# A change to a kernel

A Trainium2 kernel in Tile for eight cores. Each change is traced through the code before it is run; then its result is given, and at the end why.

## The inputs

From the reference program:

~~~python
D_MODEL = 2048
BATCH = 1
SEQ = 256
DEPTH = 1
CHUNK = 64
Q_BLOCK = 128
MIX_WIDTH = D_MODEL
ATTN_WIDTH = MIX_WIDTH // 2
RET_WIDTH = MIX_WIDTH - ATTN_WIDTH
ATTN_HEADS = 8
HEAD_DIM = ATTN_WIDTH // ATTN_HEADS
KV_HEADS = 2
KV_WIDTH = KV_HEADS * HEAD_DIM
IDX_HEADS = 16
IDX_DIM = 64
TOPK_MAX = 256
RET_HEADS = 8
RET_DK = RET_WIDTH // RET_HEADS
RET_DV = RET_WIDTH // RET_HEADS
ROT_BASE = 10000.0
N_GROUPS = 4
EXPERTS_PER_GROUP = 8
N_EXPERTS = N_GROUPS * EXPERTS_PER_GROUP
TOP_EXPERTS = 2
EXPERT_FF = D_MODEL // 4
EPS = 1e-6
IN_SPLITS = (ATTN_WIDTH, KV_WIDTH, KV_WIDTH,
             IDX_HEADS * IDX_DIM, IDX_DIM, IDX_HEADS,
             RET_WIDTH, RET_WIDTH, RET_WIDTH, RET_WIDTH)
IN_WIDTH = sum(IN_SPLITS)
kernel_name = "hybrid_dsa_retention_hmoe"
_drawn_inputs = setup_float32
def setup_float32(seed: int = 0) -> dict:
    key = jax.random.key(0)
    ks = jax.random.split(key, 16)
    f32 = jnp.float32
    def nrm(k, shape, fan_in):
        return jax.random.normal(k, shape, f32) * (fan_in ** -0.5)
    def gain(k, shape):
        return 1.0 + 0.01 * jax.random.normal(k, shape, f32)
    return {
        "x": jax.random.normal(ks[0], (BATCH, SEQ, D_MODEL), f32),
        "norm1_g": gain(ks[1], (DEPTH, D_MODEL)),
        "w_in": nrm(ks[2], (DEPTH, D_MODEL, IN_WIDTH), D_MODEL),
        "q_norm_g": gain(ks[3], (DEPTH, HEAD_DIM)),
        "k_norm_g": gain(ks[4], (DEPTH, HEAD_DIM)),
        "idx_k_ln_w": gain(ks[5], (DEPTH, IDX_DIM)),
        "idx_k_ln_b": 0.01 * jax.random.normal(ks[6], (DEPTH, IDX_DIM), f32),
        "ret_norm_g": gain(ks[7], (DEPTH, RET_WIDTH)),
        "w_out": nrm(ks[8], (DEPTH, MIX_WIDTH, D_MODEL), MIX_WIDTH),
        "norm2_g": gain(ks[9], (DEPTH, D_MODEL)),
        "w_group": nrm(ks[10], (DEPTH, D_MODEL, N_GROUPS), D_MODEL),
        "w_router": nrm(ks[11], (DEPTH, N_GROUPS, D_MODEL, EXPERTS_PER_GROUP), D_MODEL),
        "w1": nrm(ks[12], (DEPTH, N_EXPERTS, D_MODEL, EXPERT_FF), D_MODEL),
        "w3": nrm(ks[13], (DEPTH, N_EXPERTS, D_MODEL, EXPERT_FF), D_MODEL),
        "w2": nrm(ks[14], (DEPTH, N_EXPERTS, EXPERT_FF, D_MODEL), EXPERT_FF),
    }
def setup_float32(seed=0):
    import zlib
    import numpy as np
    out = dict(_drawn_inputs(seed))
    spreads = {}
    factors = {'q_norm_g': 5.297,
     'k_norm_g': 6.074,
     'idx_k_ln_b': 4.309,
     'ret_norm_g': 4.447,
     'norm2_g': 3.047}
    for name, (base, spread) in spreads.items():
        noise = np.random.default_rng([zlib.crc32(name.encode()), seed]).standard_normal(out[name].shape)
        drawn = base * np.exp(spread * noise) if base else spread * noise
        out[name] = __import__('jax').numpy.asarray(drawn.astype(out[name].dtype))
    for name, factor in factors.items():
        out[name] = (out[name] * factor).astype(out[name].dtype)
    return out
def setup_inputs():
    return {k: jnp.asarray(v).astype(jnp.bfloat16) for k, v in setup_float32(0).items()}
~~~

## The kernel

This version passes the check below. Parts that the changes do not touch are left out, as marked.

~~~python
import ml_dtypes
import numpy as np
import concourse.bass as bass
from concourse import mybir
from concourse.replica_groups import get_cc_xor_peer_info
F32 = mybir.dt.float32
BF16 = mybir.dt.bfloat16
A = mybir.AluOpType
AF = mybir.ActivationFunctionType
AX = mybir.AxisListType
BF16_NP = ml_dtypes.bfloat16
GROUPS = [list(range(8))]
EPS = 1e-6
NEG = -1.0e30
DEPTH = 4
CAP = 32
def input_shard_spec():
    return {}
def _tables():
    half = 64
    inv = (1.0 / (np.float32(10000.0) ** np.linspace(0.0, 1.0, half, dtype=np.float32))).astype(np.float32)
    ang = (np.arange(256, dtype=np.float32)[:, None] * inv[None, :]).astype(np.float32)
    c, s = np.cos(ang.astype(np.float64)), np.sin(ang.astype(np.float64))
    rot = np.stack([c, s]).reshape(2, 2, 128, 64).transpose(2, 0, 1, 3).reshape(128, 256).astype(np.float32)
    lg = np.log1p(-np.exp2(-5.0 - np.arange(8)))
    core = []
    for r in range(8):
        half_of = np.zeros((128, 2), np.float32)
        half_of[:, r // 4] = 1.0
        vis = np.where(np.arange(4) <= r // 2, 0.0, NEG)
        vis = np.broadcast_to(vis, (128, 4))
        n = np.arange(256).reshape(2, 128).T
        gq = np.exp(lg[r] * n)
        gk = np.exp(-lg[r] * n) * 128.0 ** -0.5
        core.append(np.concatenate([half_of, vis, gq, gk], 1).astype(np.float32))
    return rot, np.stack(core)
C_ID, C_ONE, C_CAU, C_G4, C_IO, C_F32, C_UP, C_SS, C_SH = 0, 128, 256, 384, 512, 544, 544, 672, 736
K_SEL, K_VIS, K_GQ, K_GK, K_N = 0, 2, 6, 8, 10
def kernel(tc, ins, outs):
    nc = tc.nc
    V, S, PE, G = nc.vector, nc.scalar, nc.tensor, nc.gpsimd
    rot_np, core_np = _tables()
    rot_d = nc.inline_tensor(rot_np, "tab_rot")
    core_d = nc.inline_tensor(core_np, "tab_core")
    pid = nc.partition_id()
    x_d = ins["x"][0]
    win = ins["w_in"][0]
    wout_d = ins["w_out"][0]
    with tc.sbuf_pool(name="sb", bufs=1) as sb, tc.psum_pool(name="pp", bufs=6) as pp, tc.psum_pool(name="pq", bufs=1) as pq:
        def T(name, shape, dt, off):
            return sb.tile(shape, dt, name=name, offset=off)
        def PS(shape, dt=F32, own=None):
            if own is None:
                full = pp.tile([128, 512], F32, name="bank", tag="bank")
            else:
                full = pq.tile([128, 512], F32, name=own, tag=own)
            n = int(np.prod(shape[1:]))
            if dt == F32:
                ap = full[0:shape[0], 0:n]
            else:
                ap = full[:].bitcast(dt)[0:shape[0], 0:n]
            if len(shape) == 3:
                ap = ap.rearrange("p (a b) -> p a b", a=shape[1])
            elif len(shape) == 4:
                ap = ap.rearrange("p (a b c) -> p a b c", a=shape[1], b=shape[2])
            return ap
        WB = 16384
        W0 = 65152
        wt = []
        for e in range(4):
            where = [W0 + (3 * e + i) * WB for i in range(3)] if e < 3 else [None, W0, None]
            wt.append([T(f"w{i}_{e}", [128, 16, 512] if i < 2 else [128, 4, 2048], BF16, where[i]) if where[i] is not None else None for i in range(3)])
        w2c = T("w2c", [128, 8, 4, 256], BF16, W0 + WB)
        split = [T("w0_3a", [128, 8, 512], BF16, 9216), T("w0_3b", [128, 8, 512], BF16, 30720)]
        def wcols(e, i, a, b):
            if e == 3 and i == 0:
                return split[a // 8][:, a % 8:a % 8 + b - a, :]
            return wt[e][i][:, a:b, :]
        E2 = W0 + 2 * 3 * WB
        xth = T("xth", [128, 16, 256], BF16, E2)
        xtl = T("xtl", [128, 16, 256], BF16, E2 + 8192)
        wr = T("wr", [128, 16, 512], BF16, E2 + 16384)
        o = E2 + 2 * WB
        qi = T("qi", [128, 8, 64], F32, o)
        tqs = T("tqs", [128, 256], F32, o + 2048)
        kT = T("kT", [128, 2, 256], F32, o + 3072)
        kTs = T("kTs", [128, 512], F32, o + 5120)
        ikn = T("ikn", [128, 2, 128], F32, o + 7168)
        ikT = T("ikT", [128, 256], F32, o + 8192)
        rd = T("rd", [128, 4, 256], F32, o + 9216)
        sc = T("sc", [128, 256], F32, o + 13312)
        mb = T("mb", [128, 256], F32, o + 14336)
        m8 = T("m8", [128, 8], F32, o + 15360)
        cstb = T("cstb", [128, C_SH], BF16, 0)
        cst = T("cst", [128, C_F32], F32, 1472)
        csn = T("csn", [128, 256], F32, 3648)
        cor = T("cor", [128, K_N], F32, 5696)
        vecT = T("vecT", [128, 32], F32, 5984)
        wrt = T("wrt", [128, 2, 36], F32, 6112)
        st = T("st", [128, 64], F32, 6400)
        st2 = T("st2", [128, 64], F32, 6656)
        g2b = T("g2b", [128, 256], F32, 6912)
        vrw2 = T("vrw2", [8, 128], BF16, 8896)
        vrow = T("vrow", [32, 128], BF16, 7936)
        wrb = T("wrb", [128, 4, 2, 8], BF16, 8192)
        wgb = T("wgb", [128, 2, 4], BF16, 8320)
        g2r = T("g2r", [1, 256], BF16, 8352)
        g2p = T("g2p", [128, 2], BF16, 9152)
        wsel = T("wsel", [128, 4], F32, 8864)
        xt = T("xt", [128, 2, 2048], BF16, 9216)
        wk = T("wk", [128, 16, 80], BF16, 17408)
# ... lines 112 to 129 left out
        with nc.allow_low_precision("bf16 hi/lo pairs and expert activations"):
            V.memset(warm[:], 0.0)
            V.memset(cstb[:], 1.0)
            ident = cst[:, C_ID:C_ID + 128]
            ones = cst[:, C_ONE:C_ONE + 128]
            identb = cstb[:, C_ID:C_ID + 128]
            oneb, upb = cstb[:, C_ONE:C_ONE + 128], cstb[:, C_UP:C_UP + 128]
            ssb = cstb[:, C_SS:C_SS + 64]
            cau, g4 = cst[:, C_CAU:C_CAU + 128], cst[:, C_G4:C_G4 + 128]
            iota1 = cst[:, C_IO:C_IO + 32]
            G.affine_select(identb, oneb, [[1, 128]], A.is_equal, 0.0, base=0, channel_multiplier=-1)
            G.affine_select(upb, oneb, [[1, 128]], A.is_gt, 0.0, base=0, channel_multiplier=-1)
            G.affine_select(cau, oneb, [[1, 128]], A.is_ge, 0.0, base=0, channel_multiplier=-1)
            G.iota(iota1, [[1, 32]], base=1, channel_multiplier=0, allow_small_or_imprecise_dtypes=True)
            G.memset(ones, 1.0)
            G.tensor_copy(ident, identb)
            G.tensor_tensor(ssb, identb[:, 0:64], identb[:, 64:128], A.add)
            G.tensor_tensor(g4[:, 0:64], ident[:, 0:64], ident[:, 64:128], A.add)
            G.tensor_tensor(g4[:, 0:32], g4[:, 0:32], g4[:, 32:64], A.add)
            for i in range(1, 4):
                G.tensor_copy(g4[:, 32 * i:32 * i + 32], g4[:, 0:32])
            wps_ = PS([128, 512])
            for _ in range(12):
                PE.matmul(wps_, warm[:, 0:128], warm[:], start=True, stop=True)
            nc.sync.dma_start(out=xt[:, 0, :], in_=x_d[0:128, :])
            nc.sync.dma_start(out=vrow[0:16, :], in_=ins["norm1_g"][0].rearrange("(a b) -> a b", b=128))
            nc.sync.dma_start(out=xt[:, 1, :], in_=x_d[128:256, :])
            def load_cols(w, start, n):
                nc.sync.dma_start(out=w[:], in_=win[:, bass.ds(start, n)].rearrange("(j p) f -> p j f", p=128))
            stream = []
            small = [
                (cor[:], core_d[bass.ds(pid, 1), :, :].rearrange("o p f -> p (o f)")),
                (vrw2[2:3, :].rearrange("p (r d) -> p r d", r=2), ins["idx_k_ln_w"][:, :].unsqueeze(1).broadcast_to([1, 2, 64])),
                (vrw2[3:4, :].rearrange("p (r d) -> p r d", r=2), ins["idx_k_ln_b"][:, :].unsqueeze(1).broadcast_to([1, 2, 64])),
                (vrw2[0:1, :], ins["q_norm_g"][:, :]),
                (vrw2[1:2, :], ins["k_norm_g"][:, :]),
                (vrw2[4:5, :], ins["ret_norm_g"][:, bass.ds(pid * 128, 128)]),
                (csn[:], rot_d[:, :]),
                (g2p[:], ins["norm2_g"][0, bass.ds(pid * 256, 256)].rearrange("(p a) -> p a", a=2)),
                (g2r[:], ins["norm2_g"][:, bass.ds(pid * 256, 256)]),
                (wgb[:], ins["w_group"][0, bass.ds(pid * 256, 256), :].rearrange("(p a) g -> p a g", a=2)),
                (wrb[:], ins["w_router"][0, :, bass.ds(pid * 256, 256), :].rearrange("g (p a) e -> p g a e", a=2)),
            ]
            def load_small():
                if small:
                    out, in_ = small.pop(0)
                    nc.sync.dma_start(out=out, in_=in_)
            def put(out, in_):
                d = nc.sync.dma_start(out=out, in_=in_)
                if len(stream) >= DEPTH:
                    tc.add_manual_dep(d.ins, stream[-DEPTH].ins.name, mybir.DependencyInfo(mybir.DependencyClass.Sync, mybir.DependencyReason.DATA))
                stream.append(d)
                load_small()
# ... lines 183 to 188 left out
            for c in range(4):
                for h in range(2):
                    put(wr[:, 4 * c:4 * c + 4, 256 * h:256 * h + 256], win[512 * c:512 * c + 512, bass.ds((pid // 2) * 256 + (pid % 2) * 2048 + 2640 + 1024 * h, 256)].rearrange("(j p) f -> p j f", p=128))
            def load_expert(e, which=(0, 1, 2)):
                for i in which:
                    load_part(e, i)
            def load_part(e, i, chunks=range(8)):
                src = ins[("w1", "w3", "w2")[i]][0, bass.ds(pid * 4 + e, 1), :, :].rearrange("o (j p) f -> p (o j) f", p=128)
                for c in chunks:
                    if i < 2:
                        put(wcols(e, i, 2 * c, 2 * c + 2), src[:, 2 * c:2 * c + 2, :])
                    else:
                        n, f = c // 2, 2 * (c % 2)
                        put(wt[e][i][:, f:f + 2, 512 * n:512 * n + 512], src[:, f:f + 2, 512 * n:512 * n + 512])
            def load_w2c():
                for r in range(4):
                    put(w2c[:, r], ins["w2"][0, 4 * r + 3, :, bass.ds(pid * 256, 256)].rearrange("(j p) f -> p j f", p=128))
                last = ins["w2"][0, 16:32, :, bass.ds(pid * 256, 256)].rearrange("(r e) f c -> e f r c", e=4)
                for f in range(4):
                    put(w2c[:, 4:8, f, :], last[3, 128 * f:128 * f + 128])
            def keep_warm(n):
                fill = PS([128, 512])
                for _ in range(n):
                    PE.matmul(fill, cstb[:, 0:128], cstb[:, 128:640], start=True, stop=True)
            junk = T("junk", [128, 2048], BF16, 30720)
            S.preload_act_table_set("natural_log_exp_and_others")
            eps_t = st[:, 63:64]
            V.memset(eps_t, EPS)
            def rsqrt(out, in_, scale, refine=None):
                S.activation(out, in_, AF.Ln, bias=eps_t, scale=scale)
                S.activation(out, out, AF.Exp, scale=-0.5)
            def sigmoid(out, in_):
                S.activation(out, in_, AF.Exp, scale=-1.0)
                V.tensor_scalar(out, out, 1.0, 1.0e18, A.add, A.min)
                S.activation(out, out, AF.Ln)
                S.activation(out, out, AF.Exp, scale=-1.0)
            def late(i, anchor=None):
                tc.add_manual_dep(i.ins, (anchor or last_x).ins.name, mybir.DependencyInfo(mybir.DependencyClass.NoSync, mybir.DependencyReason.DATA))
            vps = PS([128, 16], BF16)
            PE.transpose(vps, vrow[0:16, :], identb[0:16, 0:16])
            V.tensor_copy(vecT[:, 0:16], vps)
            g1T, qg, kg, lnw, lnb, rg_ = vecT[:, 0:16], vecT[:, 16:17], vecT[:, 17:18], vecT[:, 18:19], vecT[:, 19:20], vecT[:, 20:21]
            S.activation(junk[:], xt[:, 0, :], AF.Square, accum_out=st[:, 0:1])
            for k in range(16):
                tp = PS([128, 256], BF16)
                for t in range(2):
                    PE.transpose(tp[:, 128 * t:128 * t + 128], xt[:, t, 128 * k:128 * k + 128], identb)
                last_h = S.activation(xth[:, k, :], tp, AF.Copy, scale=g1T[:, k:k + 1])
                last_x = V.scalar_tensor_tensor(xtl[:, k, :], tp, g1T[:, k:k + 1], xth[:, k, :], A.mult, A.subtract)
            late(S.activation(junk[:], xt[:, 1, :], AF.Square, accum_out=st[:, 1:2]), last_h)
            rsqrt(st[:, 2:4], st[:, 0:2], 1.0 / 2048)
            V.tensor_scalar(st[:, 4:6], st[:, 0:2], EPS / 2048, EPS * EPS, A.mult, A.add)
            rstd1 = [st[:, 2:3], st[:, 3:4]]
            def project(w, n, evac):
                ps = [PS([128, n]) for _ in range(2)]
                for k in range(16):
                    for t in range(2):
                        for h, xx in enumerate((xth, xtl)):
                            PE.matmul(ps[t], xx[:, k, 128 * t:128 * t + 128], w[:, k, :], start=(k == 0 and h == 0), stop=(k == 15 and h == 1))
                for t in range(2):
                    evac(t, ps[t])
            def ag(dst, src, pat):
                with tc.collective(replica_groups=GROUPS, alternate_barrier_sems=True, shared_outs=[dst], sems=1) as cc:
                    (sem,) = cc.sems
                    inc = cc.remote_dma_broadcast_einops(dst, src, remote_sem=sem, repeat=pat)
                    cc.wait_inc(sem, inc, acquire=[dst])
            def a2a(dst, src, pat):
                with tc.collective(replica_groups=GROUPS, alternate_barrier_sems=True, shared_outs=[dst], sems=1) as cc:
                    (sem,) = cc.sems
                    inc = cc.remote_dma_broadcast_einops(dst, src, remote_sem=sem, rearrange=pat)
                    cc.wait_inc(sem, inc, acquire=[dst])
            load_expert(0)
            def evacK(t, ps):
                S.activation(pjK[:, t, :], ps, AF.Copy, scale=rstd1[t])
            mid_engines = {mybir.EngineType.PE, mybir.EngineType.DVE, mybir.EngineType.Activation}
            def project_qi(b):
                ps = PS([128, 256])
                for k in range(16):
                    for h, xx in enumerate((xth, xtl)):
                        PE.matmul(ps, wqi[:, k, 128 * b:128 * b + 128], xx[:, k, :], start=(k == 0 and h == 0), stop=(k == 15 and h == 1))
                V.tensor_copy(qis[:, :, b, :], ps.rearrange("p (s q) -> p s q", s=8))
            project(wk, 80, evacK)
# ... lines 271 to 275 left out
            for c in range(4):
                put(wo[:, 4 * c:4 * c + 4, :], wo_src[:, 4 * c:4 * c + 4, :])
            load_expert(1)
            csq = T("csq", [128, 2, 2, 2, 64], F32, 13312)
            sel = T("sel", [128, 2, 32], F32, 51264)
            rep = T("rep", [128, 2, 4, 32], F32, o + 2048)
            rps = [PS([128, 512], own=f"rp{t}") for t in range(2)]
            ret_left = [(k, t, h) for t in range(2) for k in range(16) for h in range(2)]
            def ret_mm(n):
                for _ in range(min(n, len(ret_left))):
                    k, t, h = ret_left.pop(0)
                    PE.matmul(rps[t], (xth, xtl)[h][:, k, 128 * t:128 * t + 128], wr[:, k, :], start=(k == 0 and h == 0), stop=(k == 15 and h == 1), skip_group_check=True)
            bst = st2[:, 0:12].rearrange("p (t s) -> p t s", t=2)
            mv = st2[:, 12:16].rearrange("p (t s) -> p t s", t=2)
            vis = cor[:, K_VIS:K_VIS + 4]
            with tc.manual_schedule(engines=mid_engines):
                vps2 = PS([128, 5], BF16)
                PE.transpose(vps2, vrw2[0:5, :], identb[0:5, 0:5])
                V.tensor_copy(vecT[:, 16:21], vps2)
                for t in range(2):
                    V.tensor_scalar(sel[:, t, :], ident[:, bass.ds((pid % 4) * 32, 32)], cor[:, K_SEL + t:K_SEL + t + 1], None, A.mult)
                    V.tensor_copy(rep[:, t], sel[:, t].unsqueeze(1).broadcast_to([128, 4, 32]))
                    V.tensor_scalar(sele[:, t, :], sel[:, t, :], st[:, 4 + t:5 + t], None, A.mult)
                ret_mm(6)
                wps = PS([128, 16])
                for t in range(2):
                    PE.matmul(wps, rep[:, t].rearrange("p a b -> p (a b)"), recvK[:, t, 624:640], start=(t == 0), stop=(t == 1))
                for t in range(2):
                    V.bn_stats(bst[:, t], recvK[:, t, 560:624])
                    V.bn_aggr(mv[:, t], bst[:, t])
                rsqrt(st2[:, 16:18], mv[:, :, 1], 1.0)
                V.tensor_scalar(st2[:, 28:30], mv[:, :, 1], EPS, None, A.add)
                for p4 in range(4):
                    src = wps[32 * p4:32 * p4 + 32, :].rearrange("p (h q o) -> p q o h", h=2, q=4, o=2)[:, p4]
                    V.tensor_scalar(wsel[32 * p4:32 * p4 + 32, :].rearrange("p (o h) -> p o h", o=2), src, 1.0 / 32.0, None, A.mult)
                V.tensor_tensor(st2[:, 30:32], st2[:, 16:18], st2[:, 16:18], A.mult)
                V.tensor_tensor(st2[:, 30:32], st2[:, 30:32], st2[:, 28:30], A.mult)
                V.tensor_scalar(st2[:, 30:32], st2[:, 30:32], -0.5, 1.5, A.mult, A.add)
                V.tensor_tensor(st2[:, 16:18], st2[:, 16:18], st2[:, 30:32], A.mult)
                S.copy(kvc[:].rearrange("p t (r c) -> p t r c", r=7), recvK[:].rearrange("p t (r c) -> p t r c", r=8)[:, :, 0:7, 0:74])
                eps_ = PS([128, 32])
                for t in range(2):
                    PE.matmul(eps_, ones, sele[:, t, :], start=(t == 0), stop=(t == 1))
                ret_mm(6)
                kps = PS([128, 256])
                for t in range(2):
                    for d in range(2):
                        V.tensor_scalar(ikn[:, t, 64 * d:64 * d + 64], recvK[:, t, 560:624], mv[:, t, 0:1], st2[:, 16 + t:17 + t], A.subtract, A.mult)
                    PE.transpose(kps[:, 128 * t:128 * t + 128], ikn[:, t, :], ident)
                V.tensor_scalar(ikT[:], kps, lnw, lnb, A.mult, A.add)
                V.tensor_copy(eB[:], eps_)
                ktp = PS([128, 2, 256])
# ... lines 328 to 336 left out
                S.activation(ktsf, ktpf, AF.Square)
                S.copy(ktf, ktpf)
                for od in range(2):
                    for hf in range(2):
# ... lines 341 to 343 left out
                nk = PS([128, 512])
                PE.matmul(nk, ones, ktsf, start=True, stop=True)
                sps = PS([128, 256])
                for i in range(4):
# ... lines 348 to 352 left out
                nq = PS([128, 256])
                PE.matmul(nq, ones, tqsf, start=True, stop=True)
                V.tensor_tensor(sc[:].rearrange("p (c k) -> p c k", c=4), sps.rearrange("p (c k) -> p c k", c=4), vis.unsqueeze(2).broadcast_to([128, 4, 64]), A.add)
                for r in range(8):
                    V.max(m8[:], sc[:])
                    V.match_replace(sc[:], m8[:], sc[:], -3.0e38)
                V.tensor_scalar(mb[:], sc[:], -2.0e38, NEG, A.is_gt, A.mult)
                V.scalar_tensor_tensor(tqsf.rearrange("p (a b) -> p a b", a=8), nq.rearrange("p (a b) -> p a b", a=8), 1.0 / 128, eB[:].unsqueeze(1).broadcast_to([128, 8, 32]), A.mult, A.add)
                S.activation(tqsf, tqsf, AF.Ln)
                S.activation(tqsf, tqsf, AF.Exp, scale=-0.5)
# ... lines 363 to 369 left out
                def evac_ret(t):
                    src = rps[t].rearrange("p (k h f) -> p k h f", k=2, h=2)
                    V.tensor_scalar(rsrc[:, t, :, :], src[:, :, bass.ds((pid + 1) % 2, 1), :].rearrange("p k o f -> p k (o f)"), rstd1[t], None, A.mult)
                    S.activation(rbuf[:, 0, t, :, :], src[:, :, bass.ds(pid % 2, 1), :].rearrange("p k o f -> p k (o f)"), AF.Copy, scale=rstd1[t])
                evac_ret(0)
                sm = T("sm", [128, 2, 256], F32, o + 5120)
                V.scalar_tensor_tensor(sm[:], sp, 128.0 ** -0.5, mb[:].unsqueeze(1).broadcast_to([128, 2, 256]), A.mult, A.add)
                V.tensor_reduce(st2[:, 20:22], sm[:], AX.X, A.max, negate=True)
                pr = T("pr", [128, 2, 256], F32, o + 9216)
                for g in range(2):
                    S.activation(pr[:, g, :], sm[:, g, :], AF.Exp, bias=st2[:, 20 + g:21 + g], accum_out=st2[:, 22 + g:23 + g])
                V.reciprocal(st2[:, 24:26], st2[:, 22:24])
                for g in range(2):
                    V.tensor_scalar(pr[:, g, :], pr[:, g, :], st2[:, 24 + g:25 + g], None, A.mult)
                for i in range(2):
                    for t in range(2):
                        V.tensor_scalar(csq[:, i, :, t, :], csn[:].rearrange("p (c t d) -> p c t d", c=2, t=2)[:, :, t, :], cor[:, K_GQ + 2 * i + t:K_GQ + 2 * i + t + 1], None, A.mult)
                evac_ret(1)
                ptp = PS([128, 2, 2, 128])
                for kt in range(2):
                    for g in range(2):
                        PE.transpose(ptp[:, kt, g, :], pr[:, g, 128 * kt:128 * kt + 128], ident)
                pT = T("pT", [128, 2, 2, 128], F32, o + 11264)
                S.copy(pT[:], ptp)
                ops = PS([128, 2, 128])
                for g in range(2):
                    for kt in range(2):
                        PE.matmul(ops[:, g, :], kvc[:, kt, 256 + 128 * g:384 + 128 * g], pT[:, kt, g, :], start=(kt == 0), stop=(kt == 1))
                opf = ops.rearrange("p a b -> p (a b)")
                S.copy(sA[:, 0, :], opf)
                V.tensor_tensor(sA[:, 1, :], opf, sA[:, 0, :], A.subtract)
            theirs = rbuf[:, 1].rearrange("p t k f -> p (t k f)")
            with tc.collective(replica_groups=GROUPS, alternate_barrier_sems=True, shared_outs=[theirs], sems=1) as cc:
# ... lines 403 to 416 left out
            with tc.manual_schedule(engines=mid_engines):
                def mine(ti):
                    return rbuf[:, bass.ds((pid + ti // 2) % 2, 1), :, ti % 2, :].rearrange("p o t c -> p (o t) c")
                rth = T("rth", [128, 2, 128], F32, 27648 + 512)
                S.activation(rth[:], mine(3), AF.Exp, scale=-1.0)
                rqk = T("rqk", [128, 2, 256], F32, 32768)
                rot = [[a.rearrange("p t (h d) -> p t h d", h=2) for a in (mine(i), ro1[:, i], ro2[:, i])] for i in range(2)]
                for i, (rv, r1, r2) in enumerate(rot):
                    V.tensor_tensor(r1, rv, csq[:, i, 0].unsqueeze(2).broadcast_to([128, 2, 2, 64]), A.mult)
                    V.tensor_tensor(r2, rv, csq[:, i, 1].unsqueeze(2).broadcast_to([128, 2, 2, 64]), A.mult)
                S.copy(rr[:, 0], mine(2))
                for i, (rv, r1, r2) in enumerate(rot):
                    for h in range(2):
                        V.tensor_tensor(r1[:, :, h, :], r1[:, :, h, :], r2[:, :, 1 - h, :], A.subtract if h == 0 else A.add)
                    rtp = PS([128, 256])
                    for t in range(2):
                        PE.transpose(rtp[:, 128 * t:128 * t + 128], ro1[:, i, t, :], ident)
                    S.copy(rqk[:, i, :], rtp)
                V.tensor_scalar(rth[:], rth[:], 1.0, 1.0e18, A.add, A.min)
                S.activation(rth[:], rth[:], AF.Ln)
                S.activation(rth[:], rth[:], AF.Exp, scale=-1.0)
# ... lines 438 to 442 left out
                V.tensor_tensor(inn[:, 0:128], inp[0][:, 0:128], cau, A.mult)
                S.copy(inn[:, 128:256], inp[0][:, 128:256])
                V.tensor_tensor(inn[:, 256:384], inp[1], cau, A.mult)
                gps = PS([128, 256])
                PE.matmul(gps, cstb[0:1, C_ONE:C_ONE + 128], g2r[:], start=True, stop=True)
                V.tensor_tensor(wrt[:, :, 0:4], wgb[:], g2p[:].unsqueeze(2).broadcast_to([128, 2, 4]), A.mult)
                V.tensor_tensor(wrt[:, :, 4:36].rearrange("p a (g e) -> p a g e", g=4), wrb[:].rearrange("p g a e -> p a g e"), g2p[:].unsqueeze(2).unsqueeze(2).broadcast_to([128, 2, 4, 8]), A.mult)
                V.tensor_copy(g2b[:], gps)
                rop = PS([128, 2, 128])
                PE.matmul(rop[:, 0, :], inn[:, 0:128], rr[:, 0, 0, :], start=True, stop=True)
                PE.matmul(rop[:, 1, :], inn[:, 128:256], rr[:, 0, 0, :], start=True, stop=False)
                PE.matmul(rop[:, 1, :], inn[:, 256:384], rr[:, 0, 1, :], start=False, stop=True)
                rsq = T("rsq", [128, 2, 128], F32, 36864)
# ... lines 456 to 485 left out
            with tc.manual_schedule(engines=mid_engines):
                left = [(t, r, l) for t in range(2) for r in range(8) for l in range(2)]
                def out_mm(n):
                    for _ in range(n):
                        t, r, l = left.pop(0)
                        PE.matmul(mps[t], rD[:, r, l, 128 * t:128 * t + 128], wo[:, 8 + r, :], start=False, stop=(r == 7 and l == 1), skip_group_check=True)
                xtp = [PS([128, 2, 128]) for _ in range(2)]
                lps = PS([128, 2, 36])
                def gain(t):
                    V.tensor_tensor(x2[:, t, :], mps[t], xsl[:, t, :], A.add)
                    S.activation(junk2[:], x2[:, t, :], AF.Square, accum_out=Lp[:, t, 36:37])
                def turn(t):
                    for d in range(2):
                        PE.transpose(xtp[t][:, d, :], x2[:, t, :].rearrange("p (c a) -> p a c", a=2)[:, d, :], ident)
                    S.copy(xg2T[:, t, :], xtp[t].rearrange("p d c -> p (d c)"))
                def logits(t):
                    for d in range(2):
                        PE.matmul(lps[:, t, :], xg2T[:, t, 128 * d:128 * d + 128], wrt[:, d, :], start=(d == 0), stop=(d == 1))
# ... lines 504 to 590 left out
            def s1_mm(e):
                pa = PS([128, 512])
                for k in range(8):
                    for kh in range(2):
                        for w in range(2):
                            j = 2 * kh + w
                            PE.matmul(pa[32 * j:32 * j + 32, :], XgT[:, 8 * kh + k, 32 * e:32 * e + 32], wcols(e, w, 8 * kh + k, 8 * kh + k + 1)[:, 0, :], start=(k == 0), stop=(k == 7), tile_position=(0, 32 * j))
                S.copy(ab[e % 2][:], pa)
            def s1_act(e):
                i = e % 2
                pt = PS([128, 4, 64])
                for f in range(4):
                    PE.matmul(pt[:, f, :], ab[i][:, 128 * f:128 * f + 128], ssb, start=True, stop=True)
                V.tensor_copy(tb[i][:], pt[:, :, 32:64])
                sigmoid(th[i][:], pt[:, :, 0:32])
                V.tensor_tensor(tb[i][:], tb[i][:], pt[:, :, 0:32], A.mult)
                V.tensor_tensor(mid[e][:], th[i][:], tb[i][:], A.mult)
            def stage2(Y, ns):
                for n in ns:
                    py = PS([96, 512])
                    for f in range(4):
                        for e in range(3):
                            PE.matmul(py[32 * e:32 * e + 32, :], mid[e][:, f, :], wt[e][2][:, f, 512 * n:512 * n + 512], start=(f == 0), stop=(f == 3), tile_position=(0, 32 * e))
                    if n % 2:
                        S.copy(Y[:, 512 * n:512 * n + 512], py)
                    else:
                        V.tensor_copy(Y[:, 512 * n:512 * n + 512], py)
            CG = T("CG", [128, 2, 32, 32], BF16, 47104)
            for t in range(2):
                V.tensor_tensor(CG[:, t], posm[:, t, :].unsqueeze(2).broadcast_to([128, 32, 32]), iota1.unsqueeze(1).broadcast_to([128, 32, 32]), A.is_equal)
                G.tensor_tensor(CG[:, t], CG[:, t], comb[:, t, :].unsqueeze(2).broadcast_to([128, 32, 32]), A.mult)
            CG3 = T("CG3", [128, 2, 8, 32], BF16, 51712)
            for t in range(2):
                G.tensor_copy(CG3[:, t], CG[:, t].rearrange("p (r e) s -> p r e s", r=8)[:, :, 3, :])
            B = W0 + 3 * WB
# ... lines 626 to 632 left out
            with tc.manual_schedule(engines=mid_engines):
                s1_mm(2)
                s1_act(1)
            recvM = T("recvM", [128, 8, 4, 32], BF16, B + 8192)
            Yc = T("Yc", [128, 2, 256], BF16, B + 12288)
            CT3 = T("CT3", [128, 2, 256], BF16, B + 14336)
            recvY = T("recvY", [96, 8, 256], BF16, B + 20480)
            CT = T("CT", [96, 8, 256], BF16, 21504)
            def transposed(dst, n, src):
                for h in range(4):
                    cp = PS([n, 2, 256], BF16)
                    for r in range(2):
                        for t in range(2):
                            PE.transpose(cp[:, r, 128 * t:128 * t + 128], src(2 * h + r, t), identb)
                    S.copy(dst[:, 2 * h:2 * h + 2, :], cp)
            with tc.manual_schedule(engines=mid_engines):
                s1_act(2)
                transposed(CT, 96, lambda r, t: CG[:, t, 4 * r:4 * r + 3, :].rearrange("p e s -> p (e s)"))
                Y = T("Y", [96, 2048], BF16, 47104)
                stage2(Y, range(3))
            fp = [PS([128, 256], own=f"rp{t}") for t in range(2)]
            with tc.collective(replica_groups=GROUPS, alternate_barrier_sems=True, shared_outs=[recvY[:], recvM[:]], sems=2) as cc:
                sy, sm_ = cc.sems
                with tc.manual_schedule(engines=mid_engines):
                    cp = PS([128, 2, 256], BF16)
                    for g in range(2):
                        for t in range(2):
                            PE.transpose(cp[:, g, 128 * t:128 * t + 128], CG3[:, t, 4 * g:4 * g + 4, :].rearrange("p e s -> p (e s)"), identb)
                    S.copy(CT3[:], cp)
                    s1_mm(3)
                    s1_act(3)
                    stage2(Y, range(3, 4))
                    keep_warm(9)
                im = cc.remote_dma_broadcast_einops(recvM[:].rearrange("p r f s -> p r (f s)"), mid[3][:].rearrange("p f s -> p (f s)"), remote_sem=sm_, repeat="R p f -> S p R f")
                iy = cc.remote_dma_broadcast_einops(recvY[:], Y[:].rearrange("p (s c) -> p s c", s=8), remote_sem=sy, rearrange="R p S c -> S p R c")
                cc.wait_inc(sy, iy, acquire=[recvY[:]])
                cc.wait_inc(sm_, im, acquire=[recvM[:]])
            def share(g, f):
                for j in range(4):
                    PE.matmul(py[g][32 * j:32 * j + 32, :], recvM[:, 4 * g + j, f, :], w2c[:, 4 * g + j, f, :], start=(f == 0), stop=(f == 3), tile_position=(0, 32 * j))
            def settle(g):
                S.copy(Yc[:, g, :], py[g])
            with tc.manual_schedule(engines=mid_engines):
                py = [PS([128, 256]) for _ in range(2)]
                for f in range(4):
                    share(0, f)
                settle(0)
                for t in range(2):
                    for r in range(8):
                        PE.matmul(fp[t], CT[:, r, 128 * t:128 * t + 128], recvY[:, r, :], start=(r == 0), stop=False, skip_group_check=True)
                for t in range(2):
                    PE.matmul(fp[t], CT3[:, 0, 128 * t:128 * t + 128], Yc[:, 0, :], start=False, stop=False, skip_group_check=True)
                for f in range(3):
                    share(1, f)
                share(1, 3)
                settle(1)
            recvF = [T(f"recvF{t}", [128, 2048], BF16, B + 4096 * t) for t in range(2)]
            with tc.collective(replica_groups=GROUPS, alternate_barrier_sems=True, shared_outs=[recvF[0][:], recvF[1][:]], sems=2) as cc:
                incs = []
                for t in range(2):
                    PE.matmul(fp[t], CT3[:, 1, 128 * t:128 * t + 128], Yc[:, 1, :], start=False, stop=True, skip_group_check=True)
                    V.tensor_tensor(fin[:, t, :], fp[t], x2[:, t, :], A.add)
                    incs.append(cc.remote_dma_broadcast_einops(recvF[t][:], fin[:, t, :], remote_sem=cc.sems[t], repeat="R p c -> S p (R c)"))
                for t in range(2):
                    cc.wait_inc(cc.sems[t], incs[t], acquire=[recvF[t][:]])
            for t in range(2):
                eng = nc.sync if t == 0 else S
                eng.dma_start(out=outs[0][0, 128 * t:128 * t + 128, :], in_=recvF[t][:])
            INT_OK = "a count of at most 256 tokens"
            most = nc.values_load(cnt[0:1, 0:1], min_val=0, max_val=256, skip_runtime_bounds_check_because=INT_OK)
            with tc.If(most > CAP):
                FX = T("FX", [128, 2, 2048], BF16, W0)
                FT = T("FT", [128, 16, 256], BF16, W0 + 8192)
                fw = [T(f"fw{i}", [128, 16, 512] if i < 2 else [128, 4, 2048], BF16, W0 + (WB, 2 * WB, 6 * WB)[i]) for i in range(3)]
                acc = T("acc", [128, 2, 2048], F32, W0 + 5 * WB)
                outb = T("outb", [128, 2, 2048], BF16, W0 + 7 * WB)
# ... lines 709 to 712 left out
                oc = T("oc", [128, 2], F32, 13568)
                V.tensor_scalar(ow[:], posm[:], float(CAP), None, A.is_gt)
                V.tensor_tensor(ow[:], ow[:], comb[:], A.mult)
                for t in range(2):
                    V.tensor_scalar(FX[:, t, :], recvX[:, t, :], rt[:, t:t + 1], None, A.mult)
                    V.tensor_copy(acc[:, t, :], recvF[t][:])
                for k in range(16):
                    tp = PS([128, 256], BF16)
                    for t in range(2):
                        PE.transpose(tp[:, 128 * t:128 * t + 128], FX[:, t, 128 * k:128 * k + 128], identb)
                    S.copy(FT[:, k, :], tp)
                with tc.For_i(0, 32) as e:
                    n_e = nc.values_load(cnt[0:1, bass.ds(e + 1, 1)], min_val=0, max_val=256, skip_runtime_bounds_check_because=INT_OK)
                    with tc.If(n_e > CAP):
# ... lines 727 to 730 left out
                        for t in range(2):
# ... lines 732 to 735 left out
                            S.activation(sg[:], hp[0], AF.Exp, scale=-1.0)
                            V.tensor_scalar(sg[:], sg[:], 1.0, None, A.add)
                            V.reciprocal(sg[:], sg[:])
                            V.tensor_tensor(sg[:], sg[:], hp[0], A.mult)
                            V.tensor_tensor(sg[:], sg[:], hp[1], A.mult)
                            V.tensor_scalar(fm[:], sg[:], oc[:, t:t + 1], None, A.mult)
                            tp = PS([128, 4, 128], BF16)
                            for f in range(4):
                                PE.transpose(tp[:, f, :], fm[:, 128 * f:128 * f + 128], identb)
                            V.tensor_copy(fmT[:], tp)
                            for n in range(4):
                                yp = PS([128, 512])
                                for f in range(4):
                                    PE.matmul(yp, fmT[:, f, :], fw[2][:, f, 512 * n:512 * n + 512], start=(f == 0), stop=(f == 3))
                                V.tensor_tensor(acc[:, t, 512 * n:512 * n + 512], acc[:, t, 512 * n:512 * n + 512], yp, A.add)
                for t in range(2):
                    S.copy(outb[:, t, :], acc[:, t, :])
                    nc.sync.dma_start(out=outs[0][0, 128 * t:128 * t + 128, :], in_=outb[:, t, :])
~~~

## The check

Each version is built for the chip and then run in the instruction-level simulator with its race detector on. The run must end, and the outputs must be finite and agree with the reference within bounds. A version can fail by a data race, a semaphore race, a deadlock, NaN or inf, wrong values, a read of memory that it has not written, or a refusal by the build. The simulator fills memory that was never written with NaN and refuses most reads of bytes that still belong to an earlier tile. Tile gives a tile its slot at its first write; tiles of one tag take their slots in the order in which the code first writes them, while other ready work may be reordered; a deadlock over slots is found when the kernel is built. The race detector takes semaphore waits and drains, with what follows from them, as order. Queue order serves between TensorE's matmuls and transposes, except in the row-tile case below; on another engine it does not order a compute instruction's write after an earlier compute instruction's read, whatever the distance. It also counts as data races, when nothing orders them, two engines on one PSUM bank and 32-partition quadrant, reads included; two matmuls from different row tiles of one tiling mode into one bank and quadrant; and two Pool instructions in which different Q7 cores both read or both write the same 16 partitions, the cores being counted from each operand's start partition. A wait on an engine's compute instruction covers its earlier compute instructions. Most reads of SBUF or PSUM bytes last written under another tensor's name are refused, padding included.

## Change 1, to the kernel above

~~~diff
--- before.py
+++ after.py
@@ -21,7 +21,8 @@
     inv = (1.0 / (np.float32(10000.0) ** np.linspace(0.0, 1.0, half, dtype=np.float32))).astype(np.float32)
     ang = (np.arange(256, dtype=np.float32)[:, None] * inv[None, :]).astype(np.float32)
     c, s = np.cos(ang.astype(np.float64)), np.sin(ang.astype(np.float64))
-    rot = np.stack([c, s]).reshape(2, 2, 128, 64).transpose(2, 0, 1, 3).reshape(128, 256).astype(np.float32)
+    rot = np.concatenate([c[:128], s[:128]], 1).astype(np.float32)
+    turn = np.concatenate([c[128:129], s[128:129]], 1).astype(np.float32)
     lg = np.log1p(-np.exp2(-5.0 - np.arange(8)))
     core = []
     for r in range(8):
@@ -33,13 +34,14 @@
         gq = np.exp(lg[r] * n)
         gk = np.exp(-lg[r] * n) * 128.0 ** -0.5
         core.append(np.concatenate([half_of, vis, gq, gk], 1).astype(np.float32))
-    return rot, np.stack(core)
+    return rot, turn, np.stack(core)
 C_ID, C_ONE, C_CAU, C_G4, C_IO, C_F32, C_UP, C_SS, C_SH = 0, 128, 256, 384, 512, 544, 544, 672, 736
 K_SEL, K_VIS, K_GQ, K_GK, K_N = 0, 2, 6, 8, 10
 def kernel(tc, ins, outs):
     nc = tc.nc
     V, S, PE, G = nc.vector, nc.scalar, nc.tensor, nc.gpsimd
-    rot_np, core_np = _tables()
+    rot_np, turn_np, core_np = _tables()
+    turn_d = nc.inline_tensor(turn_np, "tab_turn")
     rot_d = nc.inline_tensor(rot_np, "tab_rot")
     core_d = nc.inline_tensor(core_np, "tab_core")
     pid = nc.partition_id()
@@ -93,7 +95,9 @@
         m8 = T("m8", [128, 8], F32, o + 15360)
         cstb = T("cstb", [128, C_SH], BF16, 0)
         cst = T("cst", [128, C_F32], F32, 1472)
-        csn = T("csn", [128, 256], F32, 3648)
+        csn = T("csn", [128, 2, 2, 64], F32, 3648)
+        rotr = T("rotr", [1, 128], F32, 5760)
+        rotm = T("rotm", [128, 2, 2, 64], F32, o + 14336)
         cor = T("cor", [128, K_N], F32, 5696)
         vecT = T("vecT", [128, 32], F32, 5984)
         wrt = T("wrt", [128, 2, 36], F32, 6112)
@@ -164,7 +168,8 @@
                 (vrw2[0:1, :], ins["q_norm_g"][:, :]),
                 (vrw2[1:2, :], ins["k_norm_g"][:, :]),
                 (vrw2[4:5, :], ins["ret_norm_g"][:, bass.ds(pid * 128, 128)]),
-                (csn[:], rot_d[:, :]),
+                (csn[:, 0], rot_d[:, :].rearrange("p (c d) -> p c d", c=2)),
+                (rotr[:], turn_d[:, :]),
                 (g2p[:], ins["norm2_g"][0, bass.ds(pid * 256, 256)].rearrange("(p a) -> p a", a=2)),
                 (g2r[:], ins["norm2_g"][:, bass.ds(pid * 256, 256)]),
                 (wgb[:], ins["w_group"][0, bass.ds(pid * 256, 256), :].rearrange("(p a) g -> p a g", a=2)),
@@ -204,8 +209,10 @@
                 for r in range(4):
                     put(w2c[:, r], ins["w2"][0, 4 * r + 3, :, bass.ds(pid * 256, 256)].rearrange("(j p) f -> p j f", p=128))
                 last = ins["w2"][0, 16:32, :, bass.ds(pid * 256, 256)].rearrange("(r e) f c -> e f r c", e=4)
-                for f in range(4):
+                for f in range(3):
                     put(w2c[:, 4:8, f, :], last[3, 128 * f:128 * f + 128])
+                for h in range(2):
+                    put(w2c[:, 4 + 2 * h:6 + 2 * h, 3, :], last[3, 384:512, 2 * h:2 * h + 2])
             def keep_warm(n):
                 fill = PS([128, 512])
                 for _ in range(n):
@@ -297,6 +304,12 @@
                     V.tensor_copy(rep[:, t], sel[:, t].unsqueeze(1).broadcast_to([128, 4, 32]))
                     V.tensor_scalar(sele[:, t, :], sel[:, t, :], st[:, 4 + t:5 + t], None, A.mult)
                 ret_mm(6)
+                bps = PS([128, 2, 64])
+                PE.matmul(bps.rearrange("p c d -> p (c d)"), ones[0:1, :], rotr[:], start=True, stop=True)
+                for i in range(2):
+                    V.tensor_tensor(rotm[:, i], csn[:, 0], bps[:, i:i + 1, :].broadcast_to([128, 2, 64]), A.mult)
+                V.tensor_tensor(csn[:, 1, 0, :], rotm[:, 0, 0, :], rotm[:, 1, 1, :], A.subtract)
+                V.tensor_tensor(csn[:, 1, 1, :], rotm[:, 0, 1, :], rotm[:, 1, 0, :], A.add)
                 wps = PS([128, 16])
                 for t in range(2):
                     PE.matmul(wps, rep[:, t].rearrange("p a b -> p (a b)"), recvK[:, t, 624:640], start=(t == 0), stop=(t == 1))
@@ -383,7 +396,7 @@
                     V.tensor_scalar(pr[:, g, :], pr[:, g, :], st2[:, 24 + g:25 + g], None, A.mult)
                 for i in range(2):
                     for t in range(2):
-                        V.tensor_scalar(csq[:, i, :, t, :], csn[:].rearrange("p (c t d) -> p c t d", c=2, t=2)[:, :, t, :], cor[:, K_GQ + 2 * i + t:K_GQ + 2 * i + t + 1], None, A.mult)
+                        V.tensor_scalar(csq[:, i, :, t, :], csn[:, t], cor[:, K_GQ + 2 * i + t:K_GQ + 2 * i + t + 1], None, A.mult)
                 evac_ret(1)
                 ptp = PS([128, 2, 2, 128])
                 for kt in range(2):
@@ -669,7 +682,7 @@
                 cc.wait_inc(sm_, im, acquire=[recvM[:]])
             def share(g, f):
                 for j in range(4):
-                    PE.matmul(py[g][32 * j:32 * j + 32, :], recvM[:, 4 * g + j, f, :], w2c[:, 4 * g + j, f, :], start=(f == 0), stop=(f == 3), tile_position=(0, 32 * j))
+                    PE.matmul(py[g][32 * j:32 * j + 32, :], recvM[:, 4 * g + j, f, :], w2c[:, 4 * g + j, f, :], start=(f == 0), stop=(f == 3 - g), tile_position=(0, 32 * j))
             def settle(g):
                 S.copy(Yc[:, g, :], py[g])
             with tc.manual_schedule(engines=mid_engines):
@@ -677,20 +690,39 @@
                 for f in range(4):
                     share(0, f)
                 settle(0)
-                for t in range(2):
+                MT = T("MT", [128, 128], BF16, B + 13312)
+                PT = T("PT", [128, 4, 256], BF16, B + 10240)
+                mtp = PS([128, 128], BF16)
+                V.tensor_copy(PT[:, 0, 0:128].rearrange("p (r s) -> p r s", r=4), recvM[:, 4:8, 3, :])
+                PE.transpose(mtp, PT[:, 0, 0:128], identb)
+                V.tensor_copy(MT[:], mtp)
+                def earlier(t):
                     for r in range(8):
                         PE.matmul(fp[t], CT[:, r, 128 * t:128 * t + 128], recvY[:, r, :], start=(r == 0), stop=False, skip_group_check=True)
+                def latest(t, h, stop=False):
+                    for r in (2 * h, 2 * h + 1):
+                        PE.matmul(fp[t], PT[:, r, 128 * t:128 * t + 128], w2c[:, 4 + r, 3, :], start=False, stop=(stop and r == 2 * h + 1), skip_group_check=True)
+                earlier(0)
+                for h in range(2):
+                    pt_ = PS([128, 2, 256])
+                    for r in (2 * h, 2 * h + 1):
+                        PE.matmul(pt_[:, r % 2, :], MT[32 * r:32 * r + 32, :], CT3[32 * r:32 * r + 32, 1, :], start=True, stop=True, tile_position=(32 * r, 0))
+                    (S.copy if h == 0 else V.tensor_copy)(PT[:, 2 * h:2 * h + 2, :], pt_)
+                earlier(1)
                 for t in range(2):
                     PE.matmul(fp[t], CT3[:, 0, 128 * t:128 * t + 128], Yc[:, 0, :], start=False, stop=False, skip_group_check=True)
                 for f in range(3):
                     share(1, f)
-                share(1, 3)
                 settle(1)
+                for t in range(2):
+                    latest(t, 0)
+                for t in range(2):
+                    PE.matmul(fp[t], CT3[:, 1, 128 * t:128 * t + 128], Yc[:, 1, :], start=False, stop=False, skip_group_check=True)
             recvF = [T(f"recvF{t}", [128, 2048], BF16, B + 4096 * t) for t in range(2)]
             with tc.collective(replica_groups=GROUPS, alternate_barrier_sems=True, shared_outs=[recvF[0][:], recvF[1][:]], sems=2) as cc:
                 incs = []
                 for t in range(2):
-                    PE.matmul(fp[t], CT3[:, 1, 128 * t:128 * t + 128], Yc[:, 1, :], start=False, stop=True, skip_group_check=True)
+                    latest(t, 1, stop=True)
                     V.tensor_tensor(fin[:, t, :], fp[t], x2[:, t, :], A.add)
                     incs.append(cc.remote_dma_broadcast_einops(recvF[t][:], fin[:, t, :], remote_sem=cc.sems[t], repeat="R p c -> S p (R c)"))
                 for t in range(2):
~~~

### Trace

1. Hunks in order.
 - `_tables`: `rot` becomes [128,128] (cos, sin of rows 0 to 127); `turn` is [1,128], row 128.
 - `kernel` unpacks three tables and adds `turn_d`.
 - Tiles: `csn` is reshaped to [128,2,2,64]; `rotr` [1,128] F32 is added at 5760, and `rotm` [128,2,2,64] F32 at `o + 14336`.
 - `small`: the `csn` DMA now writes only `csn[:, 0]`, and a `rotr` DMA is added as index 7 of 12.
 - `load_w2c`: the f=3 load is split into two halves.
 - First mid block: a one-row matmul into a new "bank" tile `bps`, then four Vector operations that fill `csn[:, 1]`.
 - `csq` reads `csn[:, t]`.
 - `share`: `stop` comes at f=2 for g=1.
 - Last mid block: `MT`, `PT`, `mtp`, two `pt_` banks and row-tiled matmuls; `latest` adds to `fp`.

2. Are the rotated angles right? The angle is linear in position, so row 128+n is row n turned by row 128. `rotm[:, 0]` is (c·c128, s·c128) and `rotm[:, 1]` is (c·s128, s·s128). `csn[:, 1, 0, :]` is c·c128 − s·s128, and `csn[:, 1, 1, :]` is s·c128 + c·s128. Both identities hold. `csn[:, t]` is [128,2,64], matching `csq[:, i, :, t, :]`.

3. Sizes of the new first-block tiles. `csn` is 256·4 = 1024 bytes, 3648 to 4672, unchanged. `rotm` is 1024 bytes at `o + 14336`, exactly the bytes of `mb`. Its readers are the two `csn[:, 1]` operations, which stand before `V.tensor_scalar(mb[:], ...)`, so in code order `mb` comes after the last use.

4. Does `rotr` fit its gap? `cor` is 10·4 = 40 bytes at 5696, padded to 5760. `vecT` begins at 5984, so the gap is 224 bytes. `rotr` has 128·4 = 512 bytes per partition and spans 5760 to 6272. `vecT` spans 5984 to 6112 and `wrt` spans 6112 to 6400. Thus `rotr` covers all of `vecT` and 160 bytes of `wrt`. A one-partition shape does not escape this: partition 0 is used by all three tiles.

5. Which overlapping tile is written first in code order? Every `put` ends in `load_small()`, which pops one entry. The printed `wr` loop makes 4·2 = 8 puts: trip 1 pops at least index 0 (`cor`), trip 7 at least index 6 (`csn`), and trip 8 at least index 7, `(rotr[:], turn_d[:, :])`. Hidden lines 183 to 188 can only make it earlier. The first write of `vecT`, `V.tensor_copy(vecT[:, 0:16], vps)`, stands after that loop. So `rotr` owns the bytes first, and `vecT` needs them next.

6. When can `rotr` give the bytes up? Its only reader is `PE.matmul(bps..., ones[0:1, :], rotr[:], ...)` in the first mid block. A tile's release depends on all its accessors, so `vecT` gets its bytes after this matmul.

7. Can that matmul run before `vecT` is written? Its data operands, `ones` and `rotr`, would allow it. Its output is a "bank" tile, and tiles of that tag are first written in code order. Before `bps` come the sixteen `tp` tiles and the `project(wk, 80, evacK)` banks. The tag has six slots. The first six tiles with printed allocations before `bps` include `wps_`, `vps` and early `tp` tiles, and `vps` is released only after the copy into `vecT`. Each `tp` is released only after `S.activation(xth[:, k, :], tp, AF.Copy, scale=g1T[:, k:k + 1])`, where `g1T` is `vecT[:, 0:16]`. The manual block gives a second tie: PE issues `ret_mm(6)` before the `bps` matmul, and `ret_mm` reads `xth`.

8. The cycle is therefore: the `vecT` copy waits for release of `rotr`; that release waits for the `bps` matmul; that matmul stands behind `ret_mm` and the earlier banks; those need `xth`; `xth` needs `vecT`. No schedule breaks it. Were the bytes not held, the copy into `vecT` would overwrite `rotr` elements 56 to 71 on partition 0 before the matmul reads them, and the read would be refused as another tensor's bytes.

9. Last block layout. `B + 8192` plus 2048 for `recvM` ends at `B + 10240`; `PT` (2048) ends at `B + 12288`; `Yc` (1024) ends at `B + 13312`; `MT` (256) ends at `B + 13568`, below `CT3` at `B + 14336`. These do not collide.

10. Algebra of the moved share. `mtp` turns (f, r·32+s) into (r·32+s, f). Each K=32 matmul gives f by token, and `latest` contracts it with `w2c[:, 4 + r, 3, :]`. With `share(1, f)` for f below 3, all four f blocks are counted once. `stop` lands on r=3 of `latest(t, 1, stop=True)`.

11. Do the row-tiled matmuls share a bank? `pt_` is [128,2,256] F32, one 2 KiB bank. For h=0, r=0 uses `tile_position=(0, 0)` into columns 0 to 255, and r=1 uses (32, 0) into columns 256 to 511, both over all four quadrants. h=1 repeats this with rows 64 and 96. The Trainium skill's PSUM page says different row tiles may not access one bank at the same time and that software must synchronise them. Nothing sits between the two; queue order does not serve across row tiles of one tiling mode in one bank and quadrant. This is a second fault, a data race, met only if the kernel is built and reaches it.

12. Ranking: the slot cycle through `rotr` and `vecT` follows from printed offsets and code order on every schedule and would be found at build. The overwritten read is its alternative face if the bytes were not held, and the `pt_` race comes much later. The forecast is a deadlock at build.

Verdict before the run: it deadlocks (chance of passing: 3 in 100).

### Result

The version deadlocked.

~~~text
concourse.bass_interp.DeadlockException: Deadlock detected!
Tile bank_259 (needed by I-260, InstMatmult from kernel.py::242) is waiting for a slot of tag 'bank' (without tag= or offset=, a tile's tag is its name) of pool 'pp' (bufs=6); all of that tag's slots are held by bank_230, bank_234, bank_239, bank_244, bank_249, bank_254.
Tile vecT_142 (needed by I-232, InstTensorCopy from kernel.py::236) is waiting for a slot of tag 'offset=5984 bytes=128 bufs=1 align_bytes=32' of pool 'sb' (bufs=1); live tiles on the bytes of that tag's free slots: rotr_139.
If the tiles on a line above must be live at the same time, raise bufs= for their tag or give some of them another tag.
If tiles on the same bytes must be live at the same time, give one of them other bytes, for example with offset= or a larger ring window.
Core 0, ins I-237, InstActivation from kernel.py::243 deadlocked waiting for instruction I-232, InstTensorCopy from kernel.py::236 to complete in instruction I-237
Core 0, ins I-238, InstTensorScalarPtr from kernel.py::244 deadlocked waiting for instruction I-237, InstActivation from kernel.py::243 to complete in instruction I-238
Core 0, ins I-238, InstTensorScalarPtr from kernel.py::244 deadlocked waiting for instruction I-232, InstTensorCopy from kernel.py::236 to complete in instruction I-238
Core 0, ins I-242, InstActivation from kernel.py::243 deadlocked waiting for instruction I-232, InstTensorCopy from kernel.py::236 to complete in instruction I-242
Core 0, ins I-243, InstTensorScalarPtr from kernel.py::244 deadlocked waiting for instruction I-232, InstTensorCopy from kernel.py::236 to complete in instruction I-243
Core 0, ins I-243, InstTensorScalarPtr from kernel.py::244 deadlocked waiting for instruction I-242, InstActivation from kernel.py::243 to complete in instruction I-243
Core 0, ins I-252, InstActivation from kernels/tile_own_508ebb723b8
~~~

## Trying a fix

Steps 4 to 8 found it: vecT_142, needed by I-232 (line 236), awaits rotr_139; bank_259, needed by I-260 (line 242), awaits six held banks. The message is cut at its end. rotr needs 512 harmless bytes, which g2b's later-written 1024 supply; step 11's pt_ needs one bank per row tile.

~~~diff
--- before.py
+++ after.py
@@ -97,5 +97,5 @@
         cst = T("cst", [128, C_F32], F32, 1472)
         csn = T("csn", [128, 2, 2, 64], F32, 3648)
-        rotr = T("rotr", [1, 128], F32, 5760)
+        rotr = T("rotr", [1, 128], F32, 6912)
         rotm = T("rotm", [128, 2, 2, 64], F32, o + 14336)
         cor = T("cor", [128, K_N], F32, 5696)
@@ -705,8 +705,9 @@
                 earlier(0)
                 for h in range(2):
-                    pt_ = PS([128, 2, 256])
+                    pt_ = [PS([128, 256]) for _ in range(2)]
                     for r in (2 * h, 2 * h + 1):
-                        PE.matmul(pt_[:, r % 2, :], MT[32 * r:32 * r + 32, :], CT3[32 * r:32 * r + 32, 1, :], start=True, stop=True, tile_position=(32 * r, 0))
-                    (S.copy if h == 0 else V.tensor_copy)(PT[:, 2 * h:2 * h + 2, :], pt_)
+                        PE.matmul(pt_[r % 2], MT[32 * r:32 * r + 32, :], CT3[32 * r:32 * r + 32, 1, :], start=True, stop=True, tile_position=(32 * r, 0))
+                    for r in (2 * h, 2 * h + 1):
+                        (S.copy if h == 0 else V.tensor_copy)(PT[:, r, :], pt_[r % 2])
                 earlier(1)
                 for t in range(2):
~~~

At 6912 to 7424 rotr overlaps only g2b among printed tiles, and g2b is first written in a later block, after the bps matmul, so vecT is free. The four pt_ banks are evacuated before reuse and, with py, fit six slots in turn. The remaining risk is a left-out tile on the bytes of rotr, rotm, PT or MT, or a late numerical or race fault that the deadlock hid. Chance of passing: 77 in 100.

The patched version passed the check.

The run confirms that the two hunks together pass the check; it was not made on a chip. The patch cures the slot cycle: `rotr` and `vecT` no longer share bytes, and nothing of the change is given up. The first write of `g2b` now also waits for the `bps` matmul, which already stands earlier in the code. The `pt_` hunk costs four evacuations in place of two, and no run tested it alone.

## Why change 1 failed

Of two tiles placed by offset on common bytes, the one first written later in program order waits for the last use of the one written earlier. The message shows that wait: `vecT_142` has no free slot because `rotr_139` is live on its bytes. Before the change no printed tile lay on the bytes of `vecT`, so its first copy waited for no printed tile's last use.

On a chip. The build stops while the instructions are being ordered, so no program exists and nothing reaches a chip.

The trace in hindsight. The trace's forecast was right. Steps 4 to 8 decided it, with the byte sum, the first write of `rotr`, and the way from `vecT` through `xth` back to the `bps` matmul.

The message adds to step 7 which six banks hold the slots at the stop. The numbers fit `vps` (`bank_230`) and the first five `tp` (`bank_234` to `bank_254`), with `bank_259` as the sixth `tp`; `wps_`, which nothing reads, holds no slot by then.

The row-tile race of step 11 was never shown by a run: the failing version stopped at the build, and the patched version gives each `pt_` bank one matmul. The check's rule on row tiles still speaks against the old pairing.

To carry over. When a small tile is added at a fixed offset, add its full free-dimension bytes to the offset and compare with every neighbour, whatever its partition count; then see which of two overlapping tiles is written first in the code, and whether its last use can run before the other is written.
